# A change to a kernel

A Trainium2 kernel in raw Bass. Each change is traced through the code before it is run; then its result is given, and at the end why.

## The inputs

From the reference program:

~~~python
D_MODEL = 1024
BATCH = 1
SEQ = 256
DEPTH = 2
CHUNK = 64
Q_BLOCK = 128
HEAD_DIM = 64
FOX_HEADS = 8
FOX_DIM = FOX_HEADS * HEAD_DIM
GLA_HEADS = 4
GLA_DK = 64
GLA_DV = 128
GLA_QK = GLA_HEADS * GLA_DK
GLA_V = GLA_HEADS * GLA_DV
GLA_RANK = 16
GLA_TAU = 16.0
MIX_WIDTH = FOX_DIM + GLA_V
IN_COLS = 3 * FOX_DIM + FOX_HEADS + 2 * GLA_QK + 2 * GLA_V + GLA_RANK
S5_GROUP = 16
S5_GROUPS = D_MODEL // S5_GROUP
S5_STATE = 64
D_FF = 2816
N_EXPERTS = 8
TOP_K = 2
EXPERT_FF = 2816
N_EVEN = (DEPTH + 1) // 2
N_ODD = DEPTH // 2
EPS = 1e-6
N_MIXERS = 2
D_PLE = 256
RMS_EPS = 1e-6
SSD_EXPAND = 2
SSD_D_INNER = SSD_EXPAND * D_MODEL
SSD_HEAD_DIM = 64
SSD_HEADS = SSD_D_INNER // SSD_HEAD_DIM
SSD_GROUPS = 8
SSD_D_STATE = 128
SSD_CONV = 5
SSD_CHUNK = 128
SSD_BC = SSD_GROUPS * SSD_D_STATE
SSD_CONV_DIM = SSD_D_INNER + 4 * SSD_BC
SSD_IN_DIM = SSD_D_INNER + SSD_CONV_DIM + 2 * SSD_HEADS
GRID_W = 64
NA_HEAD_DIM = 64
NA_HEADS = D_MODEL // NA_HEAD_DIM
NA_WIN_ROWS = 8
def setup_inputs(seed=0):
    out = dict(first_inputs(seed))
    for name, value in second_inputs(seed + 1).items():
        if name != "x":
            out[name + "_2"] = value
    return out
def setup_inputs(seed=0):
    import zlib
    import numpy as np
    out = dict(_drawn_inputs(seed))
    spreads = {}
    factors = {'e_gla_b2': 8.0,
     'e_gla_norm': 3.807,
     'o_norm_mix': 6.099,
     'o_mod_mix_b': 3.305,
     'o_lam_re': 64.0,
     'o_log_dt': 2.887,
     'o_b_re': 3.283,
     'o_c_re': 2.778,
     'o_c_im': 3.23,
     'ffn1_norm_2': 4.876,
     'mix_norm_2': 2.843,
     'ffn2_norm_2': 7.508,
     'ple_norm_2': 58.613,
     'ple_post_norm_2': 44.857,
     'ssd_d_2': 64.0,
     'ssd_norm_2': 3.977,
     'na_q_norm_2': 28.363,
     'na_k_norm_2': 28.62,
     'na_rpb_2': 64.0,
     'ssd_conv_b_2': 5.815}
    for name, (base, spread) in spreads.items():
        noise = np.random.default_rng([zlib.crc32(name.encode()), seed]).standard_normal(out[name].shape)
        drawn = base * np.exp(spread * noise) if base else spread * noise
        out[name] = __import__('jax').numpy.asarray(drawn.astype(out[name].dtype))
    for name, factor in factors.items():
        out[name] = (out[name] * factor).astype(out[name].dtype)
    return out
~~~

## The kernel

This version passes the check below. Parts that the changes do not touch are left out, as marked.

~~~python
import math
from contextlib import ExitStack
# ... lines 3 to 8 stand in the diff
ACT = mybir.ActivationFunctionType
P = 128
D = 1024
T = 256
FF = 2816
KD = D // P
KF = FF // P
COLS = 256
SETS = 3
GU_UNITS = FF // COLS
DN_UNITS = D // COLS
# ... lines 20 to 22 left out
STAGE_UNITS = dict(
# ... lines 24 to 27 left out
class Unit:
    def __init__(self, c, v=0):
        self.c, self.v, self.r = c, v, c % SETS
    def at(self, d):
        return self.v * SETS + (self.c + d)
    def full(self):
        return self.v * 16 + 16 * (self.c // SETS + 1)
class Tally:
    def __init__(self, sem):
        self.sem, self.n, self.v = sem, 0, 0
    def up(self, ins):
        ins.then_inc(self.sem, 1)
        self.n += 1
    def wait(self, eng):
        eng.wait_ge(self.sem, self.v + self.n)
def program(nc, A, out, stages=ORDER, dump=None):
    base, n_units = {}, 0
    for name in stages:
        base[name] = n_units
        n_units += STAGE_UNITS[name]
# ... lines 48 to 68 stand in the diff
    counts = sb("counts", [1, E_EXP], I32)
    qn_col = sb("qn_col", [P, 1])
    row_max = sb("row_max", [P, 2, 2])
# ... lines 72 to 78 stand in the diff
    halves = sb("halves", [P, P])
    causal = sb("causal", [P, 3, P])
    upper = sb("upper", [P, 3, P])
    lower = sb("lower", [P, 3, P])
    vrows = sb("vrows", [P, 5, P])
    vc = sb("vc", [P, 5, P])
    mods = sb("mods", [P, 4, 24])
    gains = sb("gains", [P, 4, KD])
    c_raw_cols = sb("c_raw_cols", [P, KD])
    csil = sb("csil", [P, KD])
    small = sb("small", [P, 128])
    banks = [ctx.enter_context(nc.psum_tensor(f"bank{i}", [P, 512], F32)) for i in range(8)]
    bank_sum, bank_x = banks[7], banks[6]
    slot_full = [sem(f"slot_full{i}") for i in range(2 * SETS)]
    unit_done = sem("unit_done")
    evac = sem("evac")
    silu_ready = sem("silu_ready")
    sq_ready, sum_ready, std_ready, h_ready = (sem(s) for s in ("sq_ready", "sum_ready", "std_ready", "h_ready"))
    x_ready = sem("x_ready")
    scaled = sem("scaled")
    const_ready = sem("const_ready")
    vec_in = sem("vec_in")
    x_in, c_in = sem("x_in"), sem("c_in")
    x_tr = sem("x_tr")
    vec_tr = sem("vec_tr")
    vec_ready = sem("vec_ready")
    csil_ready = sem("csil_ready")
    mod_ready = sem("mod_ready")
    mod_dve = sem("mod_dve")
    mod_pool = sem("mod_pool")
    out_tr, out_cp, out_done = sem("out_tr"), sem("out_cp"), sem("out_done")
    cols_in = sem("cols_in")
    (prm_in, s5_dt, s5_expo, s5_mag, s5_red, s5_sin, s5_rows, s5_tr, s5_cols, range_ready, sin_ready, tab_ready, raw_in,
     b_zero, b_exp, c_exp, bc_tr, bc_cp) = (sem(n) for n in (
        "prm_in", "s5_dt", "s5_expo", "s5_mag", "s5_red", "s5_sin", "s5_rows", "s5_tr", "s5_cols", "range_ready",
        "sin_ready", "tab_ready", "raw_in", "b_zero", "b_exp", "c_exp", "bc_tr", "bc_cp"))
    bu_ready, bu_turned, turned, scanned, back_c, w_ready, w_used, y_ready, y_read, y_gelu, glu_sig = (
        sem(n) for n in ("bu_ready", "bu_turned", "turned", "scanned", "back_c", "w_ready", "w_used", "y_ready", "y_read",
                         "y_gelu", "glu_sig"))
    (logit_ready, tok_tr, tok_cp, gap_ready, gap_exp, mask_ready, pos_ready, routed, pick_ready, pick_tr, pick_cp, gathered,
     gather_cp, scattered, scatter_read) = (sem(n) for n in (
        "logit_ready", "tok_tr", "tok_cp", "gap_ready", "gap_exp", "mask_ready", "pos_ready", "routed", "pick_ready",
        "pick_tr", "pick_cp", "gathered", "gather_cp", "scattered", "scatter_read"))
    (dt_x, dt_soft, dt_ready, a_exp, dt_tr, dt_cols, pads, conv_in, conv_done, xs_ready, xs_tr, xdt_ready, cb_ready, cb_masked,
     rows_ready, rows_read, seg_ready, decay_exp, weights_f, weights_b, pair_ready, pair_read, y_gated, y_sq, y_sum, y_std,
     y_normed) = (sem(n) for n in (
# ... lines 125 to 127 left out
    rpb_in, qk_raw, qk_sq, qk_sum, qk_std, qk_ready = (
        sem(n) for n in ("rpb_in", "qk_raw", "qk_sq", "qk_sum", "qk_std", "qk_ready"))
    down_freed = sem("down_freed")
    p_in, p_tr, p_cp, post_sq, post_sum, post_std = (sem(n) for n in ("p_in", "p_tr", "p_cp", "post_sq", "post_sum", "post_std"))
    gate_x = sem("gate_x")
    gate_w = sem("gate_w")
    decay_ps, decay_x, soft_ready = sem("decay_ps"), sem("decay_x"), sem("soft_ready")
    cum_ready = sem("cum_ready")
    key_raw, key_exp, key_ready, key_used = sem("key_raw"), sem("key_exp"), sem("key_ready"), sem("key_used")
    query_raw, query_exp, query_ready = sem("query_raw"), sem("query_exp"), sem("query_ready")
    gla_scores, gla_masked, gla_out, gla_sq, gla_sum, gla_std, gla_done = (
# ... lines 139 to 144 stand in the diff
        for i in idx:
            a = a[i]
        return a.rearrange("(k p) m -> p k m", p=P)
    ROWS = [
# ... lines 149 to 154 left out
    for t, rows in enumerate(ROWS):
# ... lines 156 to 165 left out
        for half in range(2):
            vec_loads.append((vrows[row:row + 1, 1, 64 * half:64 * half + 64], A[name]))
    taps = A["ssd_conv_w_2"][0].rearrange("t (j q) -> (t j) q", q=P)
    for half in range(2):
# ... lines 170 to 176 left out
    NORMS = {}
# ... lines 178 to 188 left out
    H_BEFORE = {name: n - (name != "final" and "final" in NORMS and n > NORMS["final"][0])
                for name, (n, _, _) in NORMS.items()}
    def x_whole():
        at, now, nx = {}, (x_ready, 1), 1
        before = dict(even_in="em", even_ffn="ef", s5_in="om", moe="of", final="final", ffn1_0="ffn1_0", ssd_in="mix_0",
                      ffn2_0="ffn2_0", ple_0="ple_0", ffn1_1="ffn1_1", na_in="mix_1", ffn2_1="ffn2_1", ple_1="ple_1")
        for s in stages:
            if s in before:
                at[before[s]] = now
            if s == "moe":
                now = (scatter_read, 1 + 4 * E_EXP)
            if s in ("even_out", "even_ffn", "s5_out", "ffn1_0", "ssd_out", "ffn2_0", "ffn1_1", "na_out", "ffn2_1"):
                now = (evac, base[s] + STAGE_UNITS[s])
            if s in ("final", "ple_0", "ple_1"):
                nx += 1
                now = (x_ready, nx)
# ... lines 205 to 212 stand in the diff
            loops = count // SETS
            with eng.Fori(0, loops) as it:
                for c in range(SETS):
                    body(Unit(first + c, it + outer), it * SETS + c)
            done = loops * SETS
        for c in range(done, count):
            body(Unit(first + c, outer), c)
    def area(first, n, width=T):
        return arena[:, first * T:(first + n) * T].rearrange("p (k t) -> p k t", t=width)
    has = lambda name: name in stages
    EPS_COL, FB_COL, DTB_COL, ALOG_COL = 0, 1, 2, 3
    COL_LOADS = [(small[0:8, FB_COL:FB_COL + 1], A["e_fox_fb"].rearrange("a n -> n a"))]
    COL_LOADS += [(small[32 * d:32 * d + 32, c:c + 1], A[n][0, d:d + 1, :].rearrange("a n -> n a"))
# ... lines 226 to 253 left out
    NS = 32
# ... lines 255 to 280 left out
    ssd_seg = [[flat2(area(48, 6)), flat2(area(54, 6))], [flat2(hT[:, 0:6, :]), flat2(act[:, 16:22, :])]]
    ssd_cb = [[t[:, 3 * P * d:3 * P * (d + 1)] for d in range(2)] for t in (std, rs)]
    ssd_x = [[flat2(sq[:, 4 * b + 2 * d:4 * b + 2 * d + 2, :]).rearrange("p (s f) -> p s f", s=2) for d in range(2)] for b in range(2)]
# ... lines 284 to 287 left out
    d_rows = sb("d_rows", [16, P + 2])
    conv_buf = silu_g[:, :, :].rearrange("p r t -> p (r t)")[:, 0:4 * 260].rearrange("p (j t) -> p j t", t=260)
    na_q, na_k, na_v = area(0, 8), area(8, 8), area(16, 8, D)
    na_bias = flat2(area(24, 24)).rearrange("p (h r c) -> p h r c", h=16, c=64)
# ... lines 292 to 297 stand in the diff
    ffn_mod_parts = lambda i: sq[:, 2 * i:2 * i + 2, :]
    EF_AT = {1: 0, 2: 1, 3: 2, 6: 3, 7: 4, 8: 5}
    ef_bank = lambda i: (bank_x, bank_sum)[i % 2]
    def mod_weights(name):
        return A[name][0].rearrange("(p k) m -> p k m", p=P)
    def mod_in_ffn(eng, first, gate_up, modulation, down, early=lambda *a: None):
        def both(layer, u, i, *mod):
            early(*mod)
            layer(u, i)
            modulation(*mod)
        gate_up(Unit(first), 0)
        with eng.Fori(0, 2) as it:
            for c in range(3):
                both(gate_up, Unit(first + 1 + 2 * c, it * 2), it * 3 + (c + 1), Unit(first + 2 + 2 * c, it * 2), 0, it * 3 + c, c)
        n = first + 13
        for c in range(3):
            both(gate_up, Unit(n + 2 * c), 7 + c, Unit(n + 1 + 2 * c), 1, c, c)
        n += 6
        gate_up(Unit(n), 10)
        for i in range(3):
            both(down, Unit(n + 1 + 2 * i), i, Unit(n + 2 + 2 * i), 1, 3 + i, i)
        down(Unit(n + 7), 3)
# ... lines 320 to 326 left out
    with nc.Block() as block:
        @block.sync
        def _(sp):
            sp.dma_start(c_raw_cols[:, :], A["c"].rearrange("a (p k) -> p (a k)", p=P)).then_inc(c_in, 16)
            sp.dma_start(sq[:, :, :].rearrange("p k t -> p (k t)").rearrange("p (a d) -> p a d", a=2),
                         A["x"][0].rearrange("(a p) d -> p a d", p=P)).then_inc(x_in, 16)
            def load(u, s, src):
                kk, m = src.shape[1], src.shape[2]
                sp.dma_start(slot(u, s, kk)[:, :, 0:m], src).then_inc(slot_full[2 * u.r + s], 16)
            for dst, src in COL_LOADS:
                sp.dma_start(dst, src).then_inc(cols_in, 16)
            sp.dma_start(gla_w2[:, :], A["e_gla_w2"][0]).then_inc(cols_in, 16)
            sp.dma_start(d_rows[:, P:P + 2], A["ssd_d_2"].rearrange("a (j g) -> j (a g)", g=2)).then_inc(cols_in, 16)
            sp.dma_start(router[:, :, :], w3("o_router", 0)).then_inc(cols_in, 16)
            if has("s5_prep"):
                for n, name in enumerate(("o_lam_re", "o_lam_im")):
                    sp.dma_start(prm(n), A[name][0].rearrange("(i g) q -> i (g q)", g=2)).then_inc(prm_in, 16)
                sp.dma_start(prm(2, 2), A["o_log_dt"].rearrange("a (i g) -> i (a g)", g=2)).then_inc(prm_in, 16)
            def freed(u):
                if u.c >= SETS or not isinstance(u.v, int):
                    sp.wait_ge(unit_done, u.at(1 - SETS))
            def columns(stage, w, count=None, first=0, col0=0):
                def body(u, i):
                    freed(u)
                    for s in range(2):
                        load(u, s, w[:, :, bass.ds(i * (2 * COLS) + (col0 + s * COLS), COLS)])
                repeat(sp, base[stage] + first, count or STAGE_UNITS[stage], body)
            def rows_halved_unit(u, w, i):
                half = w.shape[1] // 2
# ... lines 356 to 361 left out
            def even_ffn():
                def gate_up(u, i):
                    freed(u)
                    for s, name in enumerate(("e_ffn_gate", "e_ffn_up")):
                        load(u, s, w3(name, 0)[:, :, bass.ds(i * COLS, COLS)])
                def modulation(u, which, i, place):
                    freed(u)
                    for s in range(2):
                        load(u, s, mod_weights(("o_mod_mix_w", "o_mod_ffn_w")[which])[:, :, bass.ds(i * (2 * COLS) + s * COLS, COLS)])
                mod_in_ffn(sp, base["even_ffn"], gate_up, modulation,
                           lambda u, i: rows_halved_unit(u, w3("e_ffn_down", 0), i))
            def ffn(stage, w_gate, w_up, w_down):
                def body(u, i):
                    freed(u)
                    for s, w in enumerate((w_gate, w_up)):
                        load(u, s, w[:, :, bass.ds(i * COLS, COLS)])
                repeat(sp, base[stage], GU_UNITS, body)
                rows_halved(base[stage] + GU_UNITS, w_down, DN_UNITS)
            def ffn2(stage, name, i):
                gu = w3(f"{name}_w_gu_2", i)
                ffn(stage, gu[:, :, 0:FF], gu[:, :, FF:2 * FF], w3(f"{name}_w_down_2", i))
            MODW = dict(mod_em="e_mod_mix_w", mod_ef="e_mod_ffn_w")
            for stage in stages:
# ... lines 385 to 399 left out
                if stage == "moe":
                    first = base[stage]
                    kinds = [A[n][0].rearrange("e (k p) m -> e p k m", p=P) for n in ("o_exp_gate", "o_exp_up", "o_exp_down")]
                    with sp.Fori(0, E_EXP) as e:
                        def expert_columns(n, col, rows=slice(0, KF)):
                            return kinds[n][bass.ds(e, 1), :, rows, col].rearrange("a p k m -> p (a k) m")
                        def body(u, i):
                            freed(u)
                            for s in range(2):
                                load(u, s, expert_columns(s, bass.ds(i * COLS, COLS), slice(0, KD)))
                        repeat(sp, first, GU_UNITS, body, outer=e * 5)
                        for i in range(DN_UNITS):
                            u = Unit(first + GU_UNITS + i, e * 5)
                            freed(u)
                            sp.sem_inc(down_freed, 1)
                            for s in range(2):
                                load(u, s, expert_columns(2, slice(i * COLS, (i + 1) * COLS), slice(11 * s, 11 * s + 11)))
# ... lines 417 to 422 left out
                    columns(stage, w, 16, first=1)
                if stage == "ssd_out":
                    rows_halved(base[stage], w3("ssd_w_out_2", 0), 4)
                if stage == "na_in":
# ... lines 427 to 440 stand in the diff
                    columns(stage, w3("ple_w_gate_2", int(stage[4])), 2)
                    columns(stage, w3("ple_w_proj_2", int(stage[4])), 2, first=2)
            sp.wait_ge(cols_in, 16 * (len(COL_LOADS) + 3))
            if has("moe"):
                sp.wait_ge(down_freed, E_EXP * DN_UNITS)
            sp.wait_ge(out_cp, 4)
            sp.dma_start(out[0].rearrange("(a p) d -> p a d", p=P),
                         sq[:, :, :].rearrange("p k t -> p (k t)").rearrange("p (a d) -> p a d", a=2)).then_inc(out_done, 16)
            sp.wait_ge(out_done, 16)
# ... lines 450 to 574 left out
        def _(pe):
            mm = nc.tensor.matmul
# ... lines 577 to 592 left out
            def banks_free(u):
                if u.c >= SETS or not isinstance(u.v, int):
                    pe.wait_ge(evac, u.at(1 - SETS))
            def wide(u, kk, rhs, ready=None, n=T):
                banks_free(u)
                for s in range(2):
                    pe.wait_ge(slot_full[2 * u.r + s], u.full())
                    w = slot(u, s, kk)
                    for t in range(2):
                        for k in range(kk):
                            if ready and s == t == 0:
                                ready(k)
                            i = mm(banks[2 * u.r + s][:, t * n:(t + 1) * n], w[:, k, t * P:(t + 1) * P], rhs(k),
                                   start=(k == 0), stop=(k == kk - 1))
                i.then_inc(unit_done, 1)
            def tokens_first(u, kk, lhs, width=COLS):
                banks_free(u)
                for s in range(2):
                    pe.wait_ge(slot_full[2 * u.r + s], u.full())
# ... lines 612 to 615 left out
                i.then_inc(unit_done, 1)
            def deep(u, kk, rhs, ready=None):
                banks_free(u)
                for s in range(2):
                    pe.wait_ge(slot_full[2 * u.r + s], u.full())
                for t in range(2):
                    for k in range(kk):
                        s, j = divmod(k, kk // 2)
                        if ready and t == 0:
                            ready(k)
                        i = mm(banks[2 * u.r][:, t * T:(t + 1) * T], slot(u, s, kk // 2)[:, j, t * P:(t + 1) * P], rhs(k),
                               start=(k == 0), stop=(k == kk - 1))
                i.then_inc(unit_done, 1)
            def norm(name):
                n = NORMS[name][0]
                pe.wait_ge(sq_ready, n + 1)
                for k in range(KD):
                    i = mm(bank_sum[:, 0:T], ones[:, 0:P], sq[:, k, :], start=(k == 0), stop=(k == KD - 1))
                i.then_inc(sum_ready, 1)
            def h_of(name):
                n = H_BEFORE[name]
                return lambda k: pe.wait_ge(h_ready, KD * n + k + 1)
            def h(k):
                return hT[:, k, :]
            def mod_sums(u, parts, bank):
# ... lines 641 to 644 left out
                i.then_inc(unit_done, 1)
# ... lines 646 to 651 left out
            def mod_ef(i):
                u = Unit(base["mod_ef"] + i)
                pe.wait_ge(mod_pool, 2 * (i + 1))
                pe.wait_ge(evac, base["mod_ef"] + max(i - 1, 0))
                mod_sums(u, ef_parts(i), ef_bank(i))
            def even_ffn():
                norm("ef")
                first = base["even_ffn"]
                ready = h_of("ef")
                def modulation(u, which, i, place):
                    banks_free(u)
                    pe.wait_ge(mod_dve, (i + (6 * which + 7)) * MOD_STEPS)
                    mod_sums(u, ffn_mod_parts(place), banks[2 * u.r])
                def hidden(k):
                    pe.wait_ge(evac, first + max(k // 2 * 2, 1))
                mod_in_ffn(pe, first, lambda u, i: wide(u, KD, h, ready if u.c == first else None), modulation,
# ... lines 668 to 684 stand in the diff
                    if h >= 2:
                        pe.wait_ge(score_max, g - 1)
                    bank = banks[h % 2]
                    for a in range(2):
                        w = at.widths[a]
                        i = mm(bank[:, at.span(a)], at.q[at.part(h), h // 2, a * P:(a + 1) * P], at.k[at.part(h), h // 2, 0:w],
                               start=True, stop=False)
                        i = mm(bank[:, at.span(a)], *at.bias(h, a), start=False, stop=True)
# ... lines 693 to 726 left out
            def even_mixer():
                norm("em")
                first = base["even_in"]
                ready = h_of("em")
                u = Unit(first)
                banks_free(u)
                for s, n in ((0, 8), (1, 16)):
                    pe.wait_ge(slot_full[2 * u.r + s], u.full())
# ... lines 735 to 738 left out
                i.then_inc(unit_done, 1)
# ... lines 740 to 742 left out
                pe.wait_ge(evac, first + 1)
# ... lines 744 to 820 left out
            def moe():
                norm("of")
                ready = h_of("of")
# ... lines 824 to 833 left out
                for b in range(4):
                    a, half = divmod(b, 2)
# ... lines 836 to 848 left out
                def expert(e, n):
# ... lines 850 to 867 left out
                    def gate_up(u, i):
                        pe.wait_ge(gather_cp, e * 4 + 4)
                        wide(u, KD, lambda k: xg[:, k, 0:n], n=n)
# ... lines 871 to 894 left out
            def ssd():
                norm("mix_0")
                first = base["ssd_in"]
                ready = h_of("mix_0")
# ... lines 899 to 918 left out
                def pair(g, n):
# ... lines 920 to 995 left out
            def ple(stage):
                i = int(stage[4])
                norm(stage)
                ready = h_of(stage)
# ... lines 1000 to 1014 left out
            for stage in stages:
# ... lines 1016 to 1029 left out
                if stage == "s5_out":
                    out_product(stage, lambda k: pe.wait_ge(evac, base["s5_glu"] + k // 4 + 1))
# ... lines 1032 to 1053 left out
            for b in range(4):
                a, half = divmod(b, 2)
                for j in range(4):
                    k = 4 * half + j
# ... lines 1058 to 1060 left out
        def _(se):
            activation = nc.scalar.activation
            tally = Tally(a_chain)
            for dst, src in vec_loads:
# ... lines 1065 to 1088 stand in the diff
                    se.wait_ge(evac, u.at(1 - SETS))
                activation(silu_g[:, u.r, :], banks[2 * u.r][:, :], ACT.Silu).then_inc(silu_ready, 1)
            def store(stage, i, dst, func=ACT.Copy, scale=1.0):
                u = Unit(base[stage] + i)
                se.wait_ge(unit_done, u.at(1))
                for s in range(2):
                    ins = activation(dst(s), banks[2 * u.r + s][:, :], func, scale=scale)
                ins.then_inc(evac, 1)
            def flat(t):
                return t.rearrange("p k t -> p (k t)")
            def by_half(v, s):
                return v[:, :, s * COLS:(s + 1) * COLS]
            def store_tokens(stage, i, v, col0=0):
                u = Unit(base[stage] + i)
                se.wait_ge(unit_done, u.at(1))
# ... lines 1104 to 1106 left out
                ins.then_inc(evac, 1)
# ... lines 1108 to 1113 left out
            def attention(at):
# ... lines 1115 to 1121 left out
                def copy(h):
# ... lines 1123 to 1127 left out
                    activation(probsT[:, h % 2, 0:n], banks[2 + h % 2][:, 0:n], ACT.Copy).then_inc(prob_cp, 1)
                def read(j):
                    se.wait_ge(head_out, at.first + 2 * j + 2)
                    activation(at.out(j), banks[4 + j % 2][:, 0:T], ACT.Copy).then_inc(heads_read, 1)
# ... lines 1132 to 1138 left out
            def even_mixer():
# ... lines 1140 to 1143 left out
                se.wait_ge(unit_done, u.at(1))
                activation(gate_in[0:8, 2, :], banks[2 * u.r][0:8, 0:T], ACT.Identity, bias=small[0:8, FB_COL:FB_COL + 1])\
                    .then_inc(gate_x, 1)
                activation(soft[0:16, 2, :], banks[2 * u.r + 1][0:16, 0:T], ACT.Copy).then_inc(evac, 1)
# ... lines 1148 to 1225 left out
            def moe():
                norm("of")
                first = base["moe"]
                for b in range(4):
                    a, half = divmod(b, 2)
                    se.wait_ge(tok_tr, b + 1)
                    activation(h_tok[:, a, half * 512:half * 512 + 512], banks[b][:, :], ACT.Copy).then_inc(tok_cp, 1)
# ... lines 1233 to 1235 left out
                def expert(e, n):
                    se.wait_ge(pick_tr, e + 1)
                    activation(pick_t[:, 0:n // P, :], bank_x[:, 0:2 * n].rearrange("p (s t) -> p s t", t=T), ACT.Copy).then_inc(pick_cp, 1)
                    for j in range(4):
                        se.wait_ge(gathered, e * 4 + (j + 1))
                        activation(xg[:, 2 * j:2 * j + 2, 0:n],
                                   (bank_sum, bank_x)[j % 2][:, 0:2 * n].rearrange("p (k t) -> p k t", k=2), ACT.Copy).then_inc(gather_cp, 1)
                    def body(u, i):
                        se.wait_ge(unit_done, u.at(1))
                        se.wait_ge(evac, u.at(1 - SETS))
                        activation(silu_g[:, u.r, 0:2 * n], banks[2 * u.r][:, 0:2 * n], ACT.Silu).then_inc(silu_ready, 1)
                    repeat(se, first, GU_UNITS, body, outer=e * 5)
                    for i in range(DN_UNITS):
                        u = Unit(first + GU_UNITS + i, e * 5)
                        se.wait_ge(unit_done, u.at(1))
                        activation(yg[:, 0:n // P, i * COLS:(i + 1) * COLS],
                                   banks[2 * u.r][:, 0:2 * n].rearrange("p (s m) -> p s m", m=COLS), ACT.Copy).then_inc(evac, 1)
                by_count(se, expert)
            def ssd():
# ... lines 1255 to 1262 left out
                se.wait_ge(unit_done, u.at(1))
                activation(dt_rows[0:64, 0, :], banks[2 * u.r][0:64, 0:T], ACT.Identity, bias=small[0:64, DTB_COL:DTB_COL + 1]).then_inc(evac, 1)
                se.wait_ge(evac, first + 1)
# ... lines 1266 to 1273 left out
                for i in range(13):
                    if i < 12:
                        u = Unit(first + 5 + i)
                        se.wait_ge(unit_done, u.at(1))
# ... lines 1278 to 1282 left out
                        ins.then_inc(evac, 1)
                    if i >= 1:
                        se.wait_ge(conv_done, i)
                        t = arena[:, 4 * (i - 1) * T:4 * i * T]
# ... lines 1287 to 1291 left out
                for half in range(2):
                    se.wait_ge(y_gated, 4 * half + 4)
                    if half == 0:
                        se.wait_ge(pair_ready, 16)
# ... lines 1296 to 1303 stand in the diff
                    if n >= 1:
                        se.wait_ge(qk_ready, n)
                    for j in range(2):
                        ins = activation(std[:, j * 2 * T:(j + 1) * 2 * T], banks[6 + j][:, :], ACT.Sqrt, bias=small[:, 0:1], scale=1.0 / 64)
                    ins.then_inc(qk_std, 1)
                for c in range(4):
                    u = Unit(first + c)
                    dst = (na_q, na_k)[c // 2]
                    se.wait_ge(unit_done, u.at(1))
                    if c >= 2:
                        se.wait_ge(qk_sum, c - 1)
                    for s in range(2):
                        activation(flat(sq[:, 4 * (c % 2) + 2 * s:4 * (c % 2) + 2 * s + 2, :]), banks[2 * u.r + s][:, :], ACT.Square)\
                            .then_inc(qk_raw, 1)
                    nc.scalar.activation(flat(dst[:, 4 * (c % 2):4 * (c % 2) + 2, :]), banks[2 * u.r][:, :], ACT.Copy).then_inc(qk_sq, 1)
                    activation(flat(dst[:, 4 * (c % 2) + 2:4 * (c % 2) + 4, :]), banks[2 * u.r + 1][:, :], ACT.Copy).then_inc(evac, 1)
# ... lines 1320 to 1325 left out
            def ple(stage):
                i = int(stage[4])
                se.wait_ge(evac, base[stage])
                nc.scalar.dma_start(p_tok, A["p_2"][i, 0].rearrange("(a p) m -> p a m", p=P)).then_inc(p_in, 16)
# ... lines 1330 to 1333 left out
                activation(flat(pT), bank_x[:, :], ACT.Copy).then_inc(p_cp, 1)
                for c in range(2):
                    store(stage, 2 + c, lambda s: flat(act[:, 8 + 4 * c + 2 * s:8 + 4 * c + 2 * s + 2, :]))
                se.wait_ge(evac, base[stage] + 4)
                activation(sq[:, :, :], act[:, 8:16, :], ACT.Square).then_inc(post_sq, 1)
                se.wait_ge(post_sum, i + 1)
                activation(std[:, 0:T], bank_sum[:, 0:T], ACT.Sqrt, bias=small[:, 0:1], scale=1.0 / D).then_inc(post_std, 1)
            for stage in stages:
# ... lines 1342 to 1351 left out
                if stage == "moe":
                    moe()
                if stage == "ssd_in":
                    ssd()
# ... lines 1356 to 1362 stand in the diff
                    norm("final")
                if stage[:4] == "ple_":
                    ple(stage)
        @block.vector
        def _(ve):
# ... lines 1368 to 1379 left out
            def norm(name):
                n, gain, shift = NORMS[name]
                ve.wait_ge(std_ready, n + 1)
                tally.up(nc.vector.reciprocal(rs[:, 0:T], std[:, 0:T]))
                tally.wait(ve)
                for k in range(KD):
                    ins = nc.vector.scalar_tensor_tensor(
                        out=(xT if name == "final" else hT)[:, k, :], in0=xT[:, k, :], scalar=gain(k), in1=rs[:, 0:T],
                        op0=ALU.mult, op1=ALU.mult)
                    if name != "final":
                        ins.then_inc(scaled if shift else h_ready, 1)
                if name == "final":
                    ins.then_inc(x_ready, 1)
            def mod_products(u, parts, before):
                for s in range(2):
                    ve.wait_ge(slot_full[2 * u.r + s], u.full())
                for k in range(KD):
                    for s in range(2):
# ... lines 1398 to 1400 left out
                        else:
                            ve.wait_ge(mod_dve, before + (2 * (k - 1) + s + 1))
# ... lines 1403 to 1405 left out
            def mod_out(u, m, i, bank):
                ve.wait_ge(unit_done, u.at(1))
                col = i * 4
                dst, bias = ((mods[:, m, col:col + 4], vc[:, 2, 24 * m + col:24 * m + col + 4]) if isinstance(i, int) else
                             (mods[:, m, bass.ds(col, 4)], vc[:, 2, bass.ds(col + 24 * m, 4)]))
                nc.vector.tensor_tensor(dst, bank[:, 0:4], bias, ALU.add).then_inc(evac, 1)
            def mod_gain(m, last):
                name = ("e_norm_mix", "e_norm_ffn", "o_norm_mix", "o_norm_ffn")[m]
                ve.wait_ge(evac, last + 1)
# ... lines 1415 to 1425 left out
            def even_ffn():
                norm("ef")
                first = base["even_ffn"]
                def gate_up(u, i):
                    ve.wait_ge(silu_ready, i + (silus[0] + 1))
                    gate_times_up(u, i)
                def products(u, which, i, place):
                    ve.wait_ge(unit_done, u.at(1 - 2 * SETS))
                    mod_products(u, ffn_mod_parts(place), (i + (6 * which + 6)) * MOD_STEPS)
                def modulation(u, which, i, place):
                    mod_out(u, 2 + which, i, banks[2 * u.r])
                def down(u, i):
                    ve.wait_ge(unit_done, u.at(1))
                    add_to_x(u, i, lambda k: mods[:, 1, 16 + k:17 + k])
                mod_in_ffn(ve, first, gate_up, modulation, down, early=products)
                silus[0] += GU_UNITS
                mod_gain(2, base["even_ffn"] + STAGE_UNITS["even_ffn"] - 1)
                mod_gain(3, base["even_ffn"] + STAGE_UNITS["even_ffn"] - 1)
            def add_to_x(u, i, gate):
                x = xT[:, 2 * i:2 * i + 2, :].rearrange("p k t -> p (k t)")
                if not callable(gate):
                    nc.vector.scalar_tensor_tensor(out=x, in0=banks[u.r * 2][:, :], scalar=gate, in1=x,
                                                   op0=ALU.mult, op1=ALU.add).then_inc(evac, 1)
                    return
                for t in range(2):
                    xt = xT[:, 2 * i + t, :]
                    ins = nc.vector.scalar_tensor_tensor(out=xt, in0=banks[u.r * 2][:, t * T:(t + 1) * T],
                                                         scalar=gate(2 * i + t), in1=xt, op0=ALU.mult, op1=ALU.add)
                ins.then_inc(evac, 1)
# ... lines 1455 to 1470 stand in the diff
            def like(t, mask):
                return t.rearrange("p (b c) -> p b c", c=64) if len(mask.shape) == 3 else t
            def attention(at):
# ... lines 1474 to 1563 left out
            def s5_prep():
# ... lines 1565 to 1573 left out
                pair = lambda t: t.rearrange("p (g q) -> p g q", g=2)
                step = dt.rearrange("p (g q) -> p g q", q=1).to_broadcast([NS, 2, 64])
# ... lines 1576 to 1586 left out
                sn, half, cs = prm(8), prm(9), prm(11)
# ... lines 1588 to 1671 left out
            def moe():
# ... lines 1673 to 1723 left out
                def expert(e, n):
                    def body(u, i):
                        ve.wait_ge(silu_ready, e * GU_UNITS + (i + (silus[0] + 1)))
                        vec.tensor_tensor(act[:, bass.ds(i * 2, 2), 0:n], silu_g[:, u.r, 0:2 * n].rearrange("p (k t) -> p k t", k=2),
                                          banks[2 * u.r + 1][:, 0:2 * n].rearrange("p (k t) -> p k t", k=2), ALU.mult).then_inc(evac, 1)
# ... lines 1729 to 1739 left out
            def ssd():
# ... lines 1741 to 1750 left out
                step = std[0:64, 2 * T:3 * T]
# ... lines 1752 to 1760 left out
                for i in range(12):
                    ve.wait_ge(evac, first + 6 + i)
                    for tap in range(5):
                        if tap:
                            tally.wait(ve)
                        for t in range(4):
                            j = 4 * i + t
                            out, src = arena[:, j * T:(j + 1) * T], conv_buf[:, t, tap:tap + T]
# ... lines 1769 to 1911 left out
            for b in range(4):
                a, half = divmod(b, 2)
# ... lines 1914 to 1930 left out
~~~

## The check

Each version is built for the chip and then run in the instruction-level simulator with its race detector on. The run must end, and the outputs must be finite and agree with the reference within bounds. A version can fail by a data race, a semaphore race, a deadlock, NaN or inf, wrong values, a read of memory that it has not written, or a refusal by the build. The simulator fills memory that was never written with NaN and refuses most reads of bytes that still belong to an earlier tile. The race detector takes semaphore waits and drains, with what follows from them, as order. Queue order serves between TensorE's matmuls and transposes, except in the row-tile case below; on another engine it does not order a compute instruction's write after an earlier compute instruction's read, whatever the distance. It also counts as data races, when nothing orders them, two engines on one PSUM bank and 32-partition quadrant, reads included; two matmuls from different row tiles of one tiling mode into one bank and quadrant; and two Pool instructions in which different Q7 cores both read or both write the same 16 partitions, the cores being counted from each operand's start partition. A wait on an engine's compute instruction covers its earlier compute instructions. Most reads of SBUF or PSUM bytes last written under another tensor's name are refused, padding included.

## Change 1, to the kernel above

~~~diff
--- before.py
+++ after.py
@@ -3,6 +3,7 @@
 import concourse.bass as bass
 from concourse import mybir
 F32 = mybir.dt.float32
+F32R = mybir.dt.float32r
 I32 = mybir.dt.int32
 U32 = mybir.dt.uint32
 ALU = mybir.AluOpType
@@ -48,21 +49,26 @@
     ctx = ExitStack()
     def sb(name, shape, dt=F32):
         return ctx.enter_context(nc.sbuf_tensor(name, shape, dt))
+    def sb_both(name, shape):
+        with nc.sbuf_tensor(name + "_r", shape, F32R) as rounded:
+            pass
+        return sb(name, shape), rounded
     def sem(name):
         return ctx.enter_context(nc.semaphore(name))
-    ring = sb("ring", [P, 2 * SETS, 11 * COLS])
+    ring, ring_r = sb_both("ring", [P, 2 * SETS, 11 * COLS])
     xT = sb("xT", [P, KD, T])
-    hT = sb("hT", [P, KD, T])
-    sq = sb("sq", [P, KD, T])
-    act = sb("act", [P, KF, T])
-    arena = sb("arena", [P, 64 * T])
+    hT, hT_r = sb_both("hT", [P, KD, T])
+    sq, sq_r = sb_both("sq", [P, KD, T])
+    act, act_r = sb_both("act", [P, KF, T])
+    store_area, store_area_r = sb_both("store_area", [P, 72 * T])
+    arena = store_area[:, 0:64 * T]
+    ptmp, rs = store_area[:, 64 * T:68 * T], store_area[:, 68 * T:72 * T]
     silu_g = sb("silu_g", [P, SETS, 2 * T])
     gla_w2 = sb("gla_w2", [16, T])
     ramp = sb("ramp", [P, T])
     window = sb("window", [P, 64])
     parity = sb("parity", [P, 10])
     s5c = sb("s5c", [P, 4, 32])
-    ptmp = sb("ptmp", [P, 4 * T])
     router = sb("router", [P, KD, E_EXP])
     route = sb("route", [P, 16, 10])
     route_u = sb("route_u", [P, 2, E_EXP], U32)
@@ -72,7 +78,6 @@
     row_sum = sb("row_sum", [P, 2, 2])
     row_inv = sb("row_inv", [P, 2, 2])
     std = sb("std", [P, 4 * T])
-    rs = sb("rs", [P, 4 * T])
     ident = sb("ident", [P, P])
     ones = sb("ones", [P, T])
     mirror = sb("mirror", [P, P])
@@ -139,6 +144,8 @@
         sem(n) for n in ("gla_scores", "gla_masked", "gla_out", "gla_sq", "gla_sum", "gla_std", "gla_done"))
     score_ready, score_max, prob_exp, prob_ready, prob_tr, prob_cp, head_out, heads_read = (
         sem(n) for n in ("score_ready", "score_max", "prob_exp", "prob_ready", "prob_tr", "prob_cp", "head_out", "heads_read"))
+    w_high, w_low, h_high, h_low, act_high, act_low = (
+        sem(n) for n in ("w_high", "w_low", "h_high", "h_low", "act_high", "act_low"))
     v_chain, a_chain, p_chain = sem("v_chain"), sem("a_chain"), sem("p_chain")
     def w3(name, *idx):
         a = A[name]
@@ -205,8 +212,8 @@
         at["end"] = now
         return at
     X_AT = x_whole()
-    def slot(u, s, kk):
-        return ring[:, 2 * u.r + s, 0:kk * COLS].rearrange("p (k m) -> p k m", m=COLS)
+    def slot(u, s, kk, rounded=False):
+        return (ring_r if rounded else ring)[:, 2 * u.r + s, 0:kk * COLS].rearrange("p (k m) -> p k m", m=COLS)
     def repeat(eng, first, count, body, outer=0):
         done = 0
         if count >= 2 * SETS and first >= SETS:
@@ -292,6 +299,21 @@
     NA = Attention(n_fox, 16, na_q, na_k, na_v, lambda j: act[:, j, :], (T, T),
                    lambda h, a: window[:, :].rearrange("p (b c) -> p b c", b=1).to_broadcast([P, 4, 64]),
                    lambda h, a: (mirror[:, :], na_bias[:, h, 2 - 2 * a:6 - 2 * a, :].rearrange("p r c -> p (r c)")))
+    SPLIT = [s for s in stages if s[:5] in ("ffn1_", "ffn2_")]
+    h_hi, h_lo, act_lo = sq_r, hT_r, act_r
+    def high_area(first, n):
+        return store_area_r[:, first * T:(first + n) * T].rearrange("p (k t) -> p k t", t=T)
+    act_hi = high_area(48, KF)
+    as_f = lambda ap: ap.bitcast(F32)
+    def gate_up_high(stage, u, s):
+        last = (base[stage] + GU_UNITS - 1) % SETS
+        return high_area(16 * ((u.r - last - 1) % SETS) + KD * s, KD)
+    def down_high(i, s):
+        return high_area(24 * (i % 2) + 11 * s, 11)
+    def slots_before(stage, i):
+        return (i + SPLIT.index(stage) * STAGE_UNITS[stage]) * 2
+    def next_unit(u):
+        return Unit(u.c + 1, u.v)
     MOD_STEPS = 2 * KD
     em_parts = lambda i: area(2 * i, 2)
     ef_parts = lambda i: sq[:, 2 * (i % 4):2 * (i % 4) + 2, :]
@@ -427,14 +449,6 @@
                     columns(stage, w3("na_w_qkv_2", 0))
                 if stage == "na_out":
                     columns(stage, w3("na_w_out_2", 0))
-                if stage == "ffn1_1" or (stage == "na_in" and not has("ffn1_1")):
-                    if has("ffn2_0"):
-                        sp.wait_ge(evac, base["ffn2_0"])
-                    for half, low in ((0, -2), (1, -3)):
-                        for i in range(6):
-                            src = bass.AP(tensor=A["na_rpb_2"].tensor, offset=(low + i + 7) * 31 + 15 - 63,
-                                          ap=[[1, 64], [15 * 31, 16], [1, 64]])
-                            sp.dma_start(na_bias[64 * half:64 * half + 64, :, i, :], src).then_inc(rpb_in, 16)
                 if stage[:5] in ("ffn1_", "ffn2_"):
                     ffn2(stage, stage[:4], int(stage[5]))
                 if stage[:4] == "ple_":
@@ -668,17 +682,54 @@
                            lambda u, i: deep(u, KF, lambda k: act[:, k, :], hidden if i == 0 else None))
             def ffn(stage, name):
                 norm(name)
-                ready = h_of(name)
-                first = base[stage]
-                wide(Unit(first), KD, h, ready)
-                repeat(pe, first + 1, GU_UNITS - 1, lambda u, i: wide(u, KD, h))
-                gu = first + GU_UNITS
-                def hidden(k):
-                    pe.wait_ge(evac, first + k // 2 + 1)
+                first, n = base[stage], SPLIT.index(stage)
+                def three_passes(out, terms, blocks, ready=None):
+                    for p, (w, x) in enumerate(terms):
+                        for k in range(blocks):
+                            if ready:
+                                ready(p, k)
+                            i = mm(out, w(k), x(k), start=(p == k == 0), stop=(p == 2 and k == blocks - 1))
+                    return i
+                def h_parts(p, k):
+                    if p == 0:
+                        pe.wait_ge(h_high, KD * n + k + 1)
+                    if p == 2:
+                        pe.wait_ge(h_low, KD * n + k + 1)
+                def gate_up(u, i):
+                    banks_free(u)
+                    for s in range(2):
+                        pe.wait_ge(w_low, slots_before(stage, i) + (s + 1))
+                        high, low = gate_up_high(stage, u, s), slot(u, s, KD, rounded=True)
+                        for t in range(2):
+                            cols = slice(t * P, (t + 1) * P)
+                            w_hi, w_lo = lambda k: high[:, k, cols], lambda k: low[:, k, cols]
+                            x_hi, x_lo = lambda k: h_hi[:, k, :], lambda k: h_lo[:, k, :]
+                            i_ = three_passes(banks[2 * u.r + s][:, t * T:(t + 1) * T],
+                                              ((w_hi, x_hi), (w_lo, x_hi), (w_hi, x_lo)), KD,
+                                              h_parts if u.c == first and s == t == 0 else None)
+                    i_.then_inc(unit_done, 1)
+                def act_parts(p, k):
+                    if p == 0:
+                        pe.wait_ge(act_high, GU_UNITS * n + k // 2 + 1)
+                    if p == 2:
+                        pe.wait_ge(act_low, GU_UNITS * n + k // 2 + 1)
+                def down(i):
+                    u = Unit(first + GU_UNITS + i)
+                    banks_free(u)
+                    pe.wait_ge(w_low, slots_before(stage, GU_UNITS + i) + 2)
+                    for t in range(2):
+                        cols = slice(t * P, (t + 1) * P)
+                        w_hi = lambda k: down_high(i, k // 11)[:, k % 11, cols]
+                        w_lo = lambda k: slot(u, k // 11, 11, rounded=True)[:, k % 11, cols]
+                        x_hi, x_lo = lambda k: act_hi[:, k, :], lambda k: act_lo[:, k, :]
+                        i_ = three_passes(banks[2 * u.r][:, t * T:(t + 1) * T],
+                                          ((w_hi, x_hi), (w_lo, x_hi), (w_hi, x_lo)), KF,
+                                          act_parts if i == t == 0 else None)
+                    i_.then_inc(unit_done, 1)
+                gate_up(Unit(first), 0)
+                repeat(pe, first + 1, GU_UNITS - 1, lambda u, i: gate_up(u, i + 1))
                 for i in range(DN_UNITS):
-                    deep(Unit(gu + i), KF, lambda k: act[:, k, :], hidden if i == 0 else None)
-            def tok(v):
-                return v
+                    down(i)
             def attention(at, banks_ready):
                 def scores(h):
                     g = at.first + h
@@ -1065,24 +1116,57 @@
                 nc.scalar.dma_start(dst, src).then_inc(vec_in, 16)
             se.wait_ge(c_in, 16)
             activation(csil[:, :], c_raw_cols[:, :], ACT.Silu).then_inc(csil_ready, 1)
-            def norm(name):
+            def norm(name, meanwhile=None):
                 n, _, shift = NORMS[name]
                 se.wait_ge(*X_AT[name])
                 activation(sq[:, :, :], xT[:, :, :], ACT.Square).then_inc(sq_ready, 1)
+                if meanwhile:
+                    meanwhile()
                 se.wait_ge(sum_ready, n + 1)
                 activation(std[:, 0:T], bank_sum[:, 0:T], ACT.Sqrt, bias=small[:, 0:1], scale=1.0 / D).then_inc(std_ready, 1)
                 if shift:
                     for k in range(KD):
                         se.wait_ge(scaled, KD * n + k + 1)
                         activation(hT[:, k, :], hT[:, k, :], ACT.Identity, bias=shift(k)).then_inc(h_ready, 1)
+            def even_ffn():
+                norm("ef")
+                mod_in_ffn(se, base["even_ffn"], lambda u, i: silu(u), lambda *a: None, lambda u, i: None)
+            def high_part(u, s, kk, dst):
+                se.wait_ge(slot_full[2 * u.r + s], u.full())
+                activation(dst, slot(u, s, kk), ACT.Copy).then_inc(w_high, 1)
             def ffn(stage, name):
-                norm(name)
                 first = base[stage]
-                if stage == "even_ffn":
-                    mod_in_ffn(se, first, lambda u, i: silu(u), lambda *a: None, lambda u, i: None)
-                else:
-                    silu(Unit(first))
-                    repeat(se, first + 1, GU_UNITS - 1, lambda u, i: silu(u))
+                def gate_up(u):
+                    for s in range(2):
+                        high_part(u, s, KD, gate_up_high(stage, u, s))
+                def down(i):
+                    u = Unit(first + GU_UNITS + i)
+                    se.wait_ge(unit_done, u.at(-1))
+                    for s in range(2):
+                        high_part(u, s, 11, down_high(i, s))
+                def hidden(u, i):
+                    se.wait_ge(evac, u.at(1))
+                    pair = act[:, 2 * i:2 * i + 2, :] if isinstance(i, int) else act[:, bass.ds(i * 2, 2), :]
+                    high = act_hi[:, 2 * i:2 * i + 2, :] if isinstance(i, int) else act_hi[:, bass.ds(i * 2, 2), :]
+                    activation(high, pair, ACT.Copy).then_inc(act_high, 1)
+                def step(u, i):
+                    if u.c == first + GU_UNITS - 1:
+                        down(0)
+                    else:
+                        se.wait_ge(unit_done, u.at(2 - SETS))
+                        gate_up(next_unit(u))
+                    silu(u)
+                    if u.c > first:
+                        hidden(Unit(u.c - 1, u.v), i - 1)
+                norm(name, meanwhile=lambda: gate_up(Unit(first)))
+                for k in range(KD):
+                    se.wait_ge(h_ready, KD * H_BEFORE[name] + k + 1)
+                    activation(h_hi[:, k, :], hT[:, k, :], ACT.Copy).then_inc(h_high, 1)
+                step(Unit(first), 0)
+                repeat(se, first + 1, GU_UNITS - 1, lambda u, i: step(u, i + 1))
+                hidden(Unit(first + GU_UNITS - 1), GU_UNITS - 1)
+                for i in range(1, DN_UNITS):
+                    down(i)
             def silu(u):
                 se.wait_ge(unit_done, u.at(1))
                 if u.c >= SETS or not isinstance(u.v, int):
@@ -1296,8 +1380,14 @@
                     activation(flat((sq, hT)[half][:, :, :]), arena[:, 8 * half * T:8 * (half + 1) * T], ACT.Square).then_inc(y_sq, 1)
                 se.wait_ge(y_sum, 1)
                 activation(std[:, 0:T], bank_sum[:, 0:T], ACT.Sqrt, bias=small[:, 0:1], scale=1.0 / 2048).then_inc(y_std, 1)
+            def load_biases():
+                for half, low in ((0, -2), (1, -3)):
+                    for i in range(6):
+                        src = bass.AP(tensor=A["na_rpb_2"].tensor, offset=(low + i + 7) * 31 + 15 - 63,
+                                      ap=[[1, 64], [15 * 31, 16], [1, 64]])
+                        nc.scalar.dma_start(na_bias[64 * half:64 * half + 64, :, i, :], src).then_inc(rpb_in, 16)
             def na():
-                norm("mix_1")
+                norm("mix_1", meanwhile=load_biases)
                 first = base["na_in"]
                 def roots(n):
                     se.wait_ge(qk_sum, n + 1)
@@ -1356,7 +1446,7 @@
                 if stage == "na_in":
                     na()
                 if stage == "even_ffn":
-                    ffn(stage, "ef")
+                    even_ffn()
                 if stage[:5] in ("ffn1_", "ffn2_"):
                     ffn(stage, stage)
                 if stage == "final":
@@ -1455,16 +1545,44 @@
             def gate_times_up(u, i):
                 nc.vector.tensor_tensor(act[:, bass.ds(i * 2, 2), :].rearrange("p k t -> p (k t)"), silu_g[:, u.r, :],
                                         banks[2 * u.r + 1][:, :], ALU.mult).then_inc(evac, 1)
+            def low_part(u, s, kk, high, before):
+                ve.wait_ge(w_high, before + (s + 1))
+                nc.vector.tensor_tensor(slot(u, s, kk, rounded=True), slot(u, s, kk), as_f(high), ALU.subtract).then_inc(w_low, 1)
             def ffn(stage, name, gate):
-                norm(name)
-                first = base[stage]
-                def body(u, i):
+                first, n = base[stage], SPLIT.index(stage)
+                def gate_up(u, i):
+                    for s in range(2):
+                        low_part(u, s, KD, gate_up_high(stage, u, s), slots_before(stage, i))
+                def down(i):
+                    for s in range(2):
+                        low_part(Unit(first + GU_UNITS + i), s, 11, down_high(i, s), slots_before(stage, GU_UNITS + i))
+                def hidden(i):
+                    ve.wait_ge(act_high, i + (GU_UNITS * n + 1))
+                    pair = act[:, 2 * i:2 * i + 2, :] if isinstance(i, int) else act[:, bass.ds(i * 2, 2), :]
+                    high = act_hi[:, 2 * i:2 * i + 2, :] if isinstance(i, int) else act_hi[:, bass.ds(i * 2, 2), :]
+                    low = act_lo[:, 2 * i:2 * i + 2, :] if isinstance(i, int) else act_lo[:, bass.ds(i * 2, 2), :]
+                    nc.vector.tensor_tensor(low, pair, as_f(high), ALU.subtract).then_inc(act_low, 1)
+                def step(u, i):
+                    if u.c == first + GU_UNITS - 1:
+                        down(0)
+                    else:
+                        gate_up(next_unit(u), i + 1)
                     ve.wait_ge(silu_ready, i + (silus[0] + 1))
                     gate_times_up(u, i)
-                body(Unit(first), 0)
-                repeat(ve, first + 1, GU_UNITS - 1, lambda u, i: body(u, i + 1))
+                    if u.c > first:
+                        hidden(i - 1)
+                gate_up(Unit(first), 0)
+                norm(name)
+                for k in range(KD):
+                    ve.wait_ge(h_high, KD * n + k + 1)
+                    nc.vector.tensor_tensor(h_lo[:, k, :], hT[:, k, :], as_f(h_hi[:, k, :]), ALU.subtract).then_inc(h_low, 1)
+                step(Unit(first), 0)
+                repeat(ve, first + 1, GU_UNITS - 1, lambda u, i: step(u, i + 1))
                 silus[0] += GU_UNITS
+                hidden(GU_UNITS - 1)
                 for i in range(DN_UNITS):
+                    if i + 1 < DN_UNITS:
+                        down(i + 1)
                     u = Unit(first + GU_UNITS + i)
                     ve.wait_ge(unit_done, u.at(1))
                     add_to_x(u, i, gate)
~~~

### Trace

1. Inventory, in diff order.
 - `F32R` is added.
 - `sb_both` allocates `name_r`, leaves its context, then allocates `name`; it serves `ring`, `hT`, `sq`, `act` and `store_area`.
 - `arena`, `ptmp` and `rs` become slices of `store_area` at T-blocks 0..64, 64..68 and 68..72; the old `ptmp` and `rs` go.
 - Six semaphores are added: `w_high` to `act_low`.
 - `slot` gains `rounded`.
 - Helpers place `act_hi` at blocks 48..70, gate/up highs at 0..48, and down highs at 0..22 or 24..46.
 - SP loses the 12 `na_bias` DMAs; ACT issues them inside `norm("mix_1")`.
 - PE `ffn` becomes three passes; `tok` goes.
 - ACT `ffn` makes the high parts; `even_ffn` is separate and its call changes.
 - DVE `ffn` makes the low parts.

2. Space and names. `ptmp` and `rs` were 4·T columns each, and 64+4+4 = 72, so storage is unchanged. Each alias is released before its twin of equal bytes is allocated, so scoped allocation gives both one address. The printed semaphores come to about 145, plus 6 = 151, below the 256 on the core, of which some are reserved.

3. Are bytes read under another name?
 - DMA writes `ring`; ACT reads `slot(u, s, kk)` and writes `store_area_r`.
 - DVE reads `ring` and, by `as_f(high)`, the same `store_area_r` handle, then writes `ring_r`. PE reads `ring_r`. The next DMA writes `ring` again.
 - `hT` is written by `norm`, read by ACT and DVE, and then overwritten as `hT_r` by the DVE instruction that reads it. PE reads only `hT_r`.
 - `sq` holds squares under `sq`, then `h_hi` under `sq_r`. `act` follows the `hT` pattern.
 - Every later norm rewrites `sq`, `hT` and `rs` before reading them, so no printed read crosses names.

4. Does `act_hi` trample `rs`? Its blocks 68 and 69 are k = 20, 21, written by `hidden(..., 10)` after `se.wait_ge(evac, u.at(1))` with u = first+10. DVE used `rs[:, 0:T]` in `norm`, well before that evac. The next `reciprocal` into `rs` comes after DVE's `unit_done` wait for the last down unit, when PE has read all of `act_hi`. Both directions are ordered.

5. Gate/up high regions. GU_UNITS = 11, so the last unit is first+10. Its region index is (−1)%3 = 2 (blocks 32..48); first+9 has 16..32 and first+8 has 0..16.
 - Step(u) writes the highs of u+1, which reuse the region of u−2. It waits `u.at(2 - SETS)` = u−1, meaning units through u−2 are done.
 - First trip, u = first: the wait is first−1, and nothing in this stage owned the region.
 - Middle trip, v=1 with c=first+2: the real unit is first+5, the wait is (first+2−1)+3 = first+4, so units through first+3 are done. That is the required owner.

6. Down high regions.
 - down(0) writes 0..22 over first+8 and first+9. Its wait `Unit(first+11).at(-1)` = first+10 proves first+9 done.
 - down(1) writes 24..46 over first+9 and first+10; its wait of first+11 proves first+10 done.
 - down(2) waits first+12, so down(0) is done. down(3) waits first+13, so down(1) is done.
 - The highest down block is 24+22 = 46, under 48, so `act_hi` is untouched.

7. Loop arithmetic. `repeat(first+1, 10)` runs three trips of three, then the tail body with c=9, which is unit first+10 and step index 10. Only that one meets `u.c == first + GU_UNITS - 1`. `next_unit` keeps v, and `full()` uses c//3, so crossing a set is right: it yields 16·(v + (c+1)//3 + 1). In the loop `hidden(i - 1)` starts at pair 0 on trip 0. Pair 10 is produced by the trailing call.

8. Counts. Each unit gives two `w_high` and two `w_low`. A stage has 11+4 = 15 units, so `slots_before` advances 30 per stage; STAGE_UNITS itself is left out, but `base[stage] + GU_UNITS` with DN_UNITS rows gives 15. PE waits s+1 for a gate/up slot and +2 for a down unit. `act_high` and `act_low` advance 11 per stage, `h_high` and `h_low` 8. Each has one incrementing engine, so no wait can be met by a foreign increment.

9. Can the engines wait in a circle?
 - PE unit u needs `w_low` of u. DVE makes it at the head of step(u−1), before waiting `silu_ready` there. ACT makes the highs at the head of step(u−1), before `silu(u-1)`.
 - SP can load u+1 once units through u−2 are done, exactly ACT's own wait.
 - DVE hidden(u−1) waits ACT hidden(u−1), which follows `silu(u)` and needs DVE's evac of u−1, already issued in step(u−1).
 - At the stage head, ACT increments `sq_ready`, makes the first highs, then waits `sum_ready`. DVE lowers that unit, then waits `std_ready`. No cycle.
 - Tail: ACT down(1) waits unit first+10, whose lows were made in step(first+9). PE down(0) needs `act_low` 11, produced before DVE's down loop. It drains.

10. Are the in-place writes ordered? DVE overwrites hT block k after `h_high`, whose increment is on ACT's read. ACT overwrites `sq` with `h_hi` after `sum_ready`, so PE's norm matmuls are over. DVE overwrites the ring slot after `w_high`, PE waits `w_low`, and SP reloads only after `unit_done`. PE's later passes reuse data whose waits ran in the first group.

11. PE legality. Both operands are F32R, written by ACT Copy or DVE subtract with F32R outputs, so rounding happens at the writer. The output is 256 fp32 columns of one bank, within the 512 that the Trainium skill's PSUM page allows. Start is `p == k == 0` and stop the last of pass 2. The t=1 start clears the bank's bits per that page, but t=0 has already finished and keeps its data. hi·hi + lo·hi + hi·lo drops only lo·lo, so values should stay near fp32.

12. Moved DMAs. Blocks 24..48 are now used by the FFN, so an early load would be lost. They are issued after `se.wait_ge(*X_AT[name])`, which for mix_1 is all evacs of ffn1_1; that follows DVE's `unit_done` waits, hence PE's last reads. There are still 12 loads of 16 on `rpb_in`. `na_q`, `na_k` and `na_v` take 0..24, disjoint. The reader's wait is in left-out lines, but its total is unchanged.

13. Neighbouring stages. ACT writes arena blocks 0..16 during the norm, after X_AT: the full evac of `ssd_out` or `na_out`, or `x_ready`. Every printed reader of arena is upstream of those. Whether a Pool instruction of SSD touches `ptmp` or arena before the FFN ends stands in left-out lines. So does any other use of `tok`; the printed code shows none.

14. Weighing. No printed fault survives. The riskiest access is ACT's down(0) write across blocks 0..22 while gate/up units are still in flight; `se.wait_ge(unit_done, u.at(-1))` closes it. What remains is hidden users of `ptmp`, `rs` or arena, and a builder objection to the aliases. The forecast is that the version passes.

Verdict before the run: it passes the check (chance of passing: 79 in 100).

### Result

The version passed the check.

## Why change 1 passed

A near version read memory that it had not written, or went out of bounds:

~~~text
RuntimeError: Attempt to read data for sbuf tensor store_area (id: 16) accessed memory that's potentially conflicting with
  - store_area_r (line 53, 
~~~

From that version to this one (the hunks that bear on the fault; 4 others are left out):

~~~diff
--- before.py
+++ after.py
@@ -301,13 +301,14 @@
                    lambda h, a: (mirror[:, :], na_bias[:, h, 2 - 2 * a:6 - 2 * a, :].rearrange("p r c -> p (r c)")))
     SPLIT = [s for s in stages if s[:5] in ("ffn1_", "ffn2_")]
-    h_hi, h_hi_r, h_lo_r = sq, sq_r, hT_r
-    act_hi, act_hi_r = (t[:, 48 * T:(48 + KF) * T].rearrange("p (k t) -> p k t", t=T) for t in (store_area, store_area_r))
-    def high_area(first, n, rounded):
-        return (store_area_r if rounded else store_area)[:, first * T:(first + n) * T].rearrange("p (k t) -> p k t", t=T)
-    def gate_up_high(stage, u, s, rounded=True):
+    h_hi, h_lo, act_lo = sq_r, hT_r, act_r
+    def high_area(first, n):
+        return store_area_r[:, first * T:(first + n) * T].rearrange("p (k t) -> p k t", t=T)
+    act_hi = high_area(48, KF)
+    as_f = lambda ap: ap.bitcast(F32)
+    def gate_up_high(stage, u, s):
         last = (base[stage] + GU_UNITS - 1) % SETS
-        return high_area(16 * ((u.r - last - 1) % SETS) + KD * s, KD, rounded)
-    def down_high(i, s, rounded=True):
-        return high_area(24 * (i % 2) + 11 * s, 11, rounded)
+        return high_area(16 * ((u.r - last - 1) % SETS) + KD * s, KD)
+    def down_high(i, s):
+        return high_area(24 * (i % 2) + 11 * s, 11)
     def slots_before(stage, i):
         return (i + SPLIT.index(stage) * STAGE_UNITS[stage]) * 2
@@ -1547,19 +1548,19 @@
             def low_part(u, s, kk, high, before):
                 ve.wait_ge(w_high, before + (s + 1))
-                nc.vector.tensor_tensor(slot(u, s, kk, rounded=True), slot(u, s, kk), high, ALU.subtract).then_inc(w_low, 1)
+                nc.vector.tensor_tensor(slot(u, s, kk, rounded=True), slot(u, s, kk), as_f(high), ALU.subtract).then_inc(w_low, 1)
             def ffn(stage, name, gate):
                 first, n = base[stage], SPLIT.index(stage)
                 def gate_up(u, i):
                     for s in range(2):
-                        low_part(u, s, KD, gate_up_high(stage, u, s, rounded=False), slots_before(stage, i))
+                        low_part(u, s, KD, gate_up_high(stage, u, s), slots_before(stage, i))
                 def down(i):
                     for s in range(2):
-                        low_part(Unit(first + GU_UNITS + i), s, 11, down_high(i, s, rounded=False), slots_before(stage, GU_UNITS + i))
+                        low_part(Unit(first + GU_UNITS + i), s, 11, down_high(i, s), slots_before(stage, GU_UNITS + i))
                 def hidden(i):
                     ve.wait_ge(act_high, i + (GU_UNITS * n + 1))
                     pair = act[:, 2 * i:2 * i + 2, :] if isinstance(i, int) else act[:, bass.ds(i * 2, 2), :]
                     high = act_hi[:, 2 * i:2 * i + 2, :] if isinstance(i, int) else act_hi[:, bass.ds(i * 2, 2), :]
-                    low = act_r[:, 2 * i:2 * i + 2, :] if isinstance(i, int) else act_r[:, bass.ds(i * 2, 2), :]
-                    nc.vector.tensor_tensor(low, pair, high, ALU.subtract).then_inc(act_low, 1)
+                    low = act_lo[:, 2 * i:2 * i + 2, :] if isinstance(i, int) else act_lo[:, bass.ds(i * 2, 2), :]
+                    nc.vector.tensor_tensor(low, pair, as_f(high), ALU.subtract).then_inc(act_low, 1)
                 def step(u, i):
                     if u.c == first + GU_UNITS - 1:
@@ -1575,5 +1576,5 @@
                 for k in range(KD):
                     ve.wait_ge(h_high, KD * n + k + 1)
-                    nc.vector.tensor_tensor(h_lo_r[:, k, :], hT[:, k, :], h_hi[:, k, :], ALU.subtract).then_inc(h_low, 1)
+                    nc.vector.tensor_tensor(h_lo[:, k, :], hT[:, k, :], as_f(h_hi[:, k, :]), ALU.subtract).then_inc(h_low, 1)
                 step(Unit(first), 0)
                 repeat(ve, first + 1, GU_UNITS - 1, lambda u, i: step(u, i + 1))
~~~

The easiest place to break was the read-back of the rounded high part. ACT writes it as `store_area_r` with `activation(dst, slot(u, s, kk), ACT.Copy)`. DVE then needs those bytes as plain F32 for its subtraction. `sb_both` puts two tensor names on one address, and the check refuses most reads of bytes last written under another name.

`as_f = lambda ap: ap.bitcast(F32)` changes only the dtype view. `high_area` slices `store_area_r` alone, so the read keeps the name under which the bytes were written.

The near version passed `gate_up_high(stage, u, s, rounded=False)`, which sliced `store_area`. Its message names exactly that: a read of `store_area` conflicting with `store_area_r`. The instruction is not printed; likely it is the first gate/up `low_part` subtraction. Its reads of `h_hi` (name `sq`) and `act_hi` (name `store_area`) had the same fault, and the diff moves them to `as_f` too.

The deciding rule comes from the stated check and the message. Order was already given by `ve.wait_ge(w_high, before + (s + 1))`, in both versions.

On a chip. No chip run of this version is shown, and a pass in the simulator leaves that open.

The trace in hindsight. The forecast was right. Step 3 decided it: DVE reads "by `as_f(high)`, the same `store_area_r` handle".
Step 13 is false: "ACT writes arena blocks 0..16 during the norm". For u = first, (−11) % 3 = 1, so the blocks are 16..32.
The recounts of 145 + 6 semaphores, and of step 6's waits and regions, hold.
Steps 8, 12 and 13 leaned on left-out lines. The pass settles, for the simulator, the doubts on `tok`, hidden users of `ptmp` and arena, and the builder's view of the aliases.

To carry over. When a change gives one SBUF region two tensor names for two dtypes, check for every read that it uses the name of the last write, with a bitcast of that handle to F32 where DVE needs the rounded bytes as plain F32.
